# A change to a kernel

A Trainium2 kernel in raw Bass. Each change is traced through the code before it is run; then its result is given, and at the end why.

## The inputs

From the reference program:

~~~python
D_MODEL = 1024
BATCH = 1
SEQ = 256
DEPTH = 1
DEC_BATCH = 8
DEC_SEQ = 8
PAST_LEN = 2048
PAGE_SIZE = 128
H_A = 4
DK_A = 128
DV_A = 128
W_A = H_A * DV_A
CONV_W = 4
CONV_DIM = 2 * H_A * DK_A + W_A
GDN_CHUNK = 64
H_B = 4
DK_B = 64
DV_B = 128
W_B = H_B * DV_B
GK_RANK = 16
GLA_GATE_NORM = 16.0
GLA_CHUNK = 16
N_EXPERTS = 32
TOP_K = 4
D_FF = 1024
SWIGLU_LIMIT = 7.0
SWIGLU_ALPHA = 1.702
MOE_BLOCK = 128
RMS_EPS = 1e-6
IN_SIZES = (CONV_DIM, W_A, H_A, H_A, H_B * DK_B, H_B * DK_B, W_B, W_B, GK_RANK, D_MODEL, D_MODEL)
IN_DIM = sum(IN_SIZES)
kernel_name = "hybrid_gdn_gla_moe_step"
_drawn_inputs = setup_inputs
def setup_inputs(seed: int = 0) -> dict:
    key = jax.random.key(seed)
    ks = jax.random.split(key, 32)
    f32 = jnp.float32
    def nrm(k, shape, scale):
        return jax.random.normal(k, shape, f32) * scale
    L = DEPTH
    dt = jnp.exp(jax.random.uniform(ks[9], (L, H_A), f32, math.log(1e-3), math.log(1e-1)))
    return {
        "x_prompt": nrm(ks[0], (BATCH, SEQ, D_MODEL), 1.0),
        "x_sample": nrm(ks[1], (DEC_BATCH, DEC_SEQ, D_MODEL), 1.0),
        "state_gdn": nrm(ks[2], (L, DEC_BATCH, H_A, DK_A, DV_A), 0.5),
        "state_gdn_conv": nrm(ks[3], (L, DEC_BATCH, CONV_W - 1, CONV_DIM), 1.0),
        "state_gla": nrm(ks[4], (L, DEC_BATCH, H_B, DK_B, DV_B), 0.5),
        "norm1_w": 1.0 + nrm(ks[5], (L, D_MODEL), 0.02),
        "w_in": nrm(ks[6], (L, D_MODEL, IN_DIM), D_MODEL ** -0.5),
        "conv_w": nrm(ks[7], (L, CONV_W, CONV_DIM), CONV_W ** -0.5),
        "a_log": jnp.log(jax.random.uniform(ks[8], (L, H_A), f32, 1.0, 16.0)),
        "dt_bias": dt + jnp.log(-jnp.expm1(-dt)),
        "gdn_norm_w": 1.0 + nrm(ks[10], (L, DV_A), 0.02),
        "gla_gk_up": nrm(ks[11], (L, GK_RANK, H_B * DK_B), GK_RANK ** -0.5),
        "gla_gk_b": nrm(ks[12], (L, H_B * DK_B), 0.01),
        "gla_norm_w": 1.0 + nrm(ks[13], (L, DV_B), 0.02),
        "w_up_a": nrm(ks[14], (L, W_A, D_MODEL), W_A ** -0.5),
        "w_up_b": nrm(ks[15], (L, W_B, D_MODEL), W_B ** -0.5),
        "w_o": nrm(ks[16], (L, D_MODEL, D_MODEL), D_MODEL ** -0.5),
        "norm2_w": 1.0 + nrm(ks[17], (L, D_MODEL), 0.02),
        "w_router": nrm(ks[18], (L, D_MODEL, N_EXPERTS), D_MODEL ** -0.5),
        "b_router": nrm(ks[19], (L, N_EXPERTS), 0.01),
        "w_gate_up": nrm(ks[20], (L, N_EXPERTS, D_MODEL, 2 * D_FF), D_MODEL ** -0.5),
        "b_gate_up": nrm(ks[21], (L, N_EXPERTS, 2 * D_FF), 0.01),
        "w_down": nrm(ks[22], (L, N_EXPERTS, D_FF, D_MODEL), D_FF ** -0.5),
        "b_down": nrm(ks[23], (L, N_EXPERTS, D_MODEL), 0.01),
        "norm_f_w": 1.0 + nrm(ks[24], (D_MODEL,), 0.02),
    }
def setup_inputs(seed=0):
    import zlib
    import numpy as np
    out = dict(_drawn_inputs(seed))
    spreads = {}
    factors = {'gla_gk_b': 8.0, 'b_gate_up': 8.0, 'b_down': 8.0, 'norm_f_w': 2.849}
    for name, (base, spread) in spreads.items():
        noise = np.random.default_rng([zlib.crc32(name.encode()), seed]).standard_normal(out[name].shape)
        drawn = base * np.exp(spread * noise) if base else spread * noise
        out[name] = jnp.asarray(drawn.astype(out[name].dtype))
    for name, factor in factors.items():
        out[name] = (out[name] * factor).astype(out[name].dtype)
    return out
~~~

## The kernel

This version passes the check below. Parts that the changes do not touch are left out, as marked.

~~~python
from contextlib import ExitStack
import concourse.bass as bass
from concourse import mybir
F32 = mybir.dt.float32
U32 = mybir.dt.uint32
I32 = mybir.dt.int32
ALU = mybir.AluOpType
ACT = mybir.ActivationFunctionType
AX_X = mybir.AxisListType.X
D = 1024
KD = D // 128
HEADS = 4
DK_A, DV = 128, 128
DK_B = 64
QKV = 3 * HEADS * 128
QT = QKV // 128
PROMPT, BATCHES, STEPS = 256, 8, 8
TOK = PROMPT + BATCHES * STEPS
# ... lines 19 to 27 left out
SLOTS = 64
# ... lines 29 to 38 left out
GU, CHUNKS = 4, 6
# ... lines 40 to 91 left out
def build(nc, x_prompt, x_sample, state_gdn, state_gdn_conv, state_gla, norm1_w, w_in, conv_w, a_log, dt_bias,
# ... lines 93 to 95 left out
    with ExitStack() as ctx:
        def sb(name, shape, dt=F32):
            return ctx.enter_context(nc.sbuf_tensor(name, shape, dt))
        def sem(name):
            return ctx.enter_context(nc.semaphore(name))
        def flat(t, a, shape):
            n = 1
            for k in shape:
                n *= k
            v = t[:, a:a + n]
            if len(shape) == 1:
                return v
            names = "abcd"[:len(shape)]
            return v.rearrange("p (" + " ".join(names) + ") -> p " + " ".join(names),
                               **dict(zip(names[1:], shape[1:])))
# ... lines 111 to 120 left out
        cat = flat(ring, W1, (QT, CATN))
# ... lines 122 to 145 left out
        xbuf = sb("xbuf", [128, 3 * D])
        x_tm = flat(xbuf, 0, (3, D))
# ... lines 148 to 156 left out
        h2b = sb("h2b", [128, QT * TOK])
        qkv = flat(h2b, 0, (QT, TOK))
        merged = flat(h2b, 0, (2, KD, 128))
        merged_s = flat(h2b, 2 * D, (KD, 64))
        gate_b23 = flat(h2b, KD * TOK, (2, TOK))
        lgp = flat(h2b, QT * TOK - 128, (128,))
# ... lines 163 to 177 left out
        tails = flat(ring, W0 + 768, (QT, 27))
# ... lines 179 to 215 left out
        ident = sb("ident", [128, 128])
        ones = sb("ones", [128, 128])
# ... lines 218 to 231 left out
        bank = [ctx.enter_context(nc.psum_tensor(f"bank{i}", [128, 512], F32)) for i in range(8)]
        xTe = flat(zgb, 0, (KD, 2 * SLOTS))
        pre = flat(zgb, 1024, (2, 512))
        y_sl = flat(hTb, 0, (D,))
        Psel = flat(oABb, 2 * D, (3, 2 * SLOTS))
        Gsel = flat(qkgb, 3 * 512, (3, 2 * SLOTS))
        GTs = flat(hTb, 1024, (TOK,))
        hm = [flat(zgb, 2048, (4, 2, SLOTS)), flat(oABb, 0, (4, 2, SLOTS))]
# ... lines 240 to 244 left out
        h2 = flat(h2b, 0, (2, D))
        h2s = flat(h2b, 2 * D, (512,))
        xs = flat(xbuf, 2 * D, (512,))
        bdn = zgb[0:EXPERTS, D:2 * D]
        b_raw = flat(h2b, 3200, (512,))
        bcol = flat(masks, 0, (4, 128))
        n2b, nfb = oABb[:, 0:D], oABb[:, D:2 * D]
        n2s, nfs = flat(vflat, 1024, (512,)), flat(xbuf, 2 * D + 512, (512,))
# ... lines 253 to 258 stand in the diff
        wfull = [sem(f"wfull{i}") for i in range(MIX + WO)]
# ... lines 260 to 267 stand in the diff
        s_x = [sem(f"x_in{i}") for i in range(3)]
        s_rows, s_small, s_misc, s_state = (sem(n) for n in (
            "rows_in", "small_in", "misc_in", "state_in"))
        s_cst, xl_ready, xg2_ready = sem("cst_in"), sem("xl_ready"), sem("xg2_ready")
        first_ready, moe_zero, s_n2p = sem("first_ready"), sem("moe_zero"), sem("n2p_in")
        wr_ready = sem("wr_ready")
        s_x2, s_bias, s_late = sem("x_again"), sem("expert_bias_in"), sem("late_in")
# ... lines 275 to 305 left out
        def mid(ap2, n):
            return ap2.unsqueeze(1).to_broadcast([ap2.shape[0], n, ap2.shape[1]])
        def last(ap2, n):
            return ap2.unsqueeze(2).to_broadcast([ap2.shape[0], ap2.shape[1], n])
        def full(eng, name):
            b, u = PSUM_USE[name]
            eng.wait_ge(pfull[b], u + 1)
            return bank[b]
# ... lines 314 to 345 left out
        def expert_chunk(e, c):
            w, r, i = (w_gate_up, 256 * c, 2) if c < GU else (w_down, 512 * (c - GU), 4)
# ... lines 348 to 360 left out
        def _(sp):
            for s in range(2):
                sp.dma_start(x_tm[:, s, :], x_prompt[0, 128 * s:128 * s + 128, :]).then_inc(s_x[s], 16)
            sp.dma_start(x_tm[0:64, 2, :], x_sample.rearrange("b t d -> (b t) d")).then_inc(s_x[2], 16)
# ... lines 365 to 371 left out
            for i in range(MIX):
                n = panels[i].shape[1]
                sp.dma_start(slot(i).rearrange("p (k n) -> p k n", k=n), panels[i]).then_inc(wfull[i], 16)
                if i == 0:
# ... lines 376 to 378 left out
                    sp.dma_start(hb[:, 0:4], dt_bias.to_broadcast([128, 4])).then_inc(s_misc, 16)
                    sp.dma_start(hb[:, 4:8], a_log.to_broadcast([128, 4])).then_inc(s_misc, 16)
# ... lines 381 to 384 left out
            sp.dma_start(brt[:, :], b_router.to_broadcast([128, EXPERTS])).then_inc(s_misc, 16)
# ... lines 386 to 406 left out
            for j in (2, 3):
                sp.dma_start(aside_5[j - 1], end_piece(GU + 1)[:, D * j:D * j + D]).then_inc(aside_5_full, 16)
            sp.dma_start(aside_4_half, end_piece(GU)[:, D * 2 + 512:D * 3]).then_inc(aside_half_full, 16)
# ... lines 410 to 413 left out
            sp.dma_start(aside_5[0], end_piece(GU + 1)[:, D:2 * D]).then_inc(aside_5_full, 16)
# ... lines 415 to 419 left out
            for g in range(PIECES + 1, 4 * CHUNKS):
                sp.wait_ge(e_free[g % PIECES], g // PIECES)
                load(g, 0)
            def load_quad(i, final=False):
                first = (i % QUADS) * 4
                for g in range(4 * CHUNKS):
                    p = g % PIECES
                    sp.wait_ge(e_free[p], i * USES + g // PIECES)
                    if final and g == 4 * CHUNKS - 1:
# ... lines 429 to 432 left out
                    elif final and g in (2 * CHUNKS - 2, 2 * CHUNKS - 1):
                        c = g - 2 * CHUNKS + CHUNKS
                        n = 2 * D + 512 if c == GU else D
# ... lines 436 to 444 left out
            sp.dma_start(y_prompt[0, 0:128, :], x_tm[:, 0, :]).then_inc(y_out, 16)
# ... lines 446 to 449 left out
            for f in range(2):
                sp.wait_ge(fin_dve, 3 + f)
                c = slice(512 * f, 512 * f + 512)
                sp.dma_start(y_prompt[0, 128:256, c], x_tm[:, 1, c]).then_inc(y_out, 16)
# ... lines 454 to 456 left out
        def _(pool):
# ... lines 458 to 462 left out
            step(pool.memset(ident[:, :], 0.0))
            select(ident[:, :], ident[:, :], [[-1, 128]], 0, 1, ALU.not_equal, 1.0)
            step(pool.memset(ones[:, :], 1.0), consts)
            select(triu[:, :], ones[:, :], [[1, 128]], 0, -1)
            for i, b in enumerate(LEVELS[1:]):
                v = blk[:, i, :].rearrange("p (n b) -> p n b", b=b)
                o = ones[:, :].rearrange("p (n b) -> p n b", b=b)
# ... lines 470 to 473 left out
            for i in range(7):
                big = blk[:, i, :] if i < 6 else ones[:, :]
                small = blk[:, i - 1, :] if i > 0 else ident[:, :]
# ... lines 477 to 479 left out
            select(pairs[:, :], ident[:, :], [[-1, 128]], 64, 1, ALU.not_equal, 1.0)
# ... lines 481 to 491 left out
            step(pool.tensor_tensor(sel4[:, :], ident[:, 0:24], ident[:, 32:56], ALU.add))
            for g in range(2, 4):
                step(pool.tensor_tensor(sel4[:, :], sel4[:, :], ident[:, 32 * g:32 * g + 24], ALU.add))
            step(pool.tensor_tensor(sel32[:, :], ident[:, 0:32], ident[:, 32:64], ALU.add))
            for g in range(2, 4):
                step(pool.tensor_tensor(sel32[:, :], sel32[:, :], ident[:, 32 * g:32 * g + 32], ALU.add))
# ... lines 498 to 517 left out
            pool.dma_start(x_tm[:, 0:2, :], x_prompt[0].rearrange("(s p) d -> p s d", p=128)).then_inc(s_x2, 16)
# ... lines 519 to 529 left out
            pool.dma_start(n2b, norm2_w.to_broadcast([128, D])).then_inc(s_late, 16)
            for f in range(2):
                r, c = slice(64 * f, 64 * f + 64), slice(512 * f, 512 * f + 512)
                pool.dma_start(n2s[r, :], norm2_w[:, c].to_broadcast([64, 512])).then_inc(s_late, 16)
            full(pool, "lg1")
            step(pool.memset(y_sl, 0.0), moe_zero)
            step(pool.memset(GTs, 0.0), moe_zero)
            pool.wait_ge(h2_ready, 1)
# ... lines 538 to 548 stand in the diff
            seen = []
            def take(name):
                assert psum_order()[len(seen)] == name, (name, psum_order()[len(seen)])
                seen.append(name)
                b, u = PSUM_USE[name]
                if u:
                    pe.wait_ge(pfree[b], u)
                return bank[b]
# ... lines 557 to 568 left out
            def busy(n):
                for _ in range(n):
                    pe.matmul(bank[7][:, 0:128], ones[:, :], ones[:, :], start=True, stop=True)
            pe.wait_ge(consts, 2)
            busy(10)
            for s in range(3):
                if s == 1:
                    pe.wait_ge(s_rows, 16 * 6)
                    o = take("cols")
                    done(pe.transpose(o[:, 0:68], rows[0:68, :], ident[0:68, 0:68]), "cols")
                n = TILE_N[s]
                pe.wait_ge(xs_ready, s + 1)
                for f in range(2):
                    o = take(f"xT{s}{f}")
                    for k in range(4):
                        mm = pe.matmul(o[:, 128 * k:128 * k + n], x_tm[0:n, s, 512 * f + 128 * k:512 * f + 128 * k + 128],
# ... lines 585 to 590 left out
            for t in range(QT):
                panel_in(t // 2)
                done(fm(f"qkv{t}", t // 2, 128 * (t % 2), hT), f"qkv{t}")
                if t == 0:
                    pe.wait_ge(s_cst, 16)
                    o = take("cst")
                    for j in range(QT):
                        mm = pe.transpose(o[:, 24 * j:24 * j + 24], cst_rows[:, 128 * j:128 * j + 128], ident[0:24, 0:24])
# ... lines 599 to 606 left out
            def square_sums(i, src, ready, first):
                o = take(f"nrm{i}")
                for h in range(HEADS):
                    pe.wait_ge(ready, first + h + 1)
                    mm = pe.matmul(o[32 * h:32 * h + 32, 0:TOK], ones[:, 0:32], src[:, h, :], start=True, stop=True)
                done(mm, f"nrm{i}")
            def spread_roots(i, src, ready):
                pe.wait_ge(ready, i + 1)
                for h in range(HEADS):
                    o = take(f"nb{4 * i + h}")
                    done(pe.matmul(o[:, 0:TOK], ones[32 * h:32 * h + 1, :], src[32 * h:32 * h + 1, :], start=True, stop=True),
# ... lines 618 to 621 left out
            def halves(o, lhs, w, start, stop, width=512):
                for f in range(2):
                    mm = pe.matmul(o[64 * f:64 * f + 64, 0:width], lhs, w[f] if isinstance(w, list) else
                                   w[:, width * f:width * f + width], start=start, stop=stop)
                return mm
            def vb(s):
# ... lines 628 to 631 left out
                for k in range(KD if s == 2 else 0):
                    mm = halves(o, hT[:, k, PROMPT:TOK], [panel(P_VB + f, KD)[:, k, :] for f in range(2)], k == 0,
# ... lines 634 to 639 left out
            for i, src in enumerate((oA, oB)):
# ... lines 641 to 680 left out
            for s in range(3):
# ... lines 682 to 684 left out
                lhs = ones[0:n, 0:n] if s < 2 else b8[0:n, 0:n]
# ... lines 686 to 694 left out
            for s in range(3):
                n, a = TILE_N[s], TILE_0[s]
                mm = pe.matmul(o[32:32 + HEADS, a:a + n], beta[0:n, s, :], ident[0:n, 0:n], start=True, stop=True)
# ... lines 698 to 1001 left out
            def place_before(s, o):
                n = TILE_N[s]
                for r in range(0, 128, n):
                    for i, q in enumerate(TILE_ORDER[:TILE_ORDER.index(s)]):
                        pe.matmul(o[r:r + n, 0:EXPERTS], ones[0:TILE_N[q], 0:n], msk[0:TILE_N[q], q, :], start=(i == 0),
# ... lines 1007 to 1013 left out
            def count(s, o):
                return pe.matmul(o[:, 0:EXPERTS], ones[0:TILE_N[s], :], msk[0:TILE_N[s], s, :], start=(s == TILE_ORDER[0]),
                                 stop=(s == TILE_ORDER[-1]))
            def first_tokens(s, f):
                o = p3(bank[FIRST[f]], 4, 2 * SLOTS)
                pe.wait_ge(first_ready, TILE_ORDER.index(s) + 1)
                for k in range(4):
                    c = 256 * (k // 2) + k % 2
                    mm = pe.matmul(o[:, k, :], x_tm[:, s, 512 * f + c:512 * f + c + 255:2], Psel[:, s, :], start=False,
                                   stop=(s == TILE_ORDER[-1]), skip_group_check=True)
                return mm
            def sample_tokens(rows_of, banks):
                for k in range(4):
                    c = 256 * (k // 2) + k % 2
                    for f in range(2):
                        u = slice(64 * f, 64 * f + 64)
                        pe.matmul(p3(bank[banks[f]], 4, 2 * SLOTS)[:, k, :], rows_of[u, c:c + 255:2], Psel[u, 2, :],
                                  start=(k == 0), stop=False, skip_group_check=True)
            def next_tokens(s, f):
                o = p3(bank[7 - f], 4, 2 * SLOTS)
# ... lines 1034 to 1039 left out
            for k in range(KD):
                if k == KD - 1:
                    pe.wait_ge(mrg_ready, KD)
                mm = halves(o, merged_s[:, k, :], wo_slot(k // 2)[:, D * (k % 2):D * (k % 2) + D], k == 0, k == KD - 1)
# ... lines 1044 to 1052 left out
            for j in range(4):
                mm = pe.transpose(o[:, 128 * j:128 * j + 128], b_raw[:, j:512:4], ident[:, :])
# ... lines 1055 to 1096 left out
            def first_weights():
                pe.wait_ge(gate_ready, 3)
                o = take("wT")
                for s in range(3):
                    n, a = TILE_N[s], TILE_0[s]
                    mm = pe.transpose(o[0:EXPERTS, a:a + n], gate_all[0:n, s, 0:EXPERTS], ident[0:n, 0:n])
# ... lines 1103 to 1106 left out
            def turn_gates():
                for s in range(3):
                    n, a = TILE_N[s], TILE_0[s]
                    mm = pe.transpose(bank[0][:, a:a + n], Gsel[0:n, s, :], ident[0:n, 0:n])
                mm.then_inc(gt_full, 1)
            def scatter(j, b, start=True):
                if j < 4:
                    s, f = j // 2, j % 2
                    mm = pe.matmul(bank[b][:, :], GTs[:, TILE_0[s]:TILE_0[s] + 128], y_sl[:, 512 * f:512 * f + 512],
                                   start=start, stop=True)
                else:
                    mm = halves(bank[b], GTs[:, PROMPT:TOK], y_sl, True, True)
                mm.then_inc(sc_full[j], 1)
            def gate_up(x, e, i, between=None, start=False):
                for k in range(KD):
# ... lines 1122 to 1128 left out
                    for q in range(2):
                        mm = halves(bank[PRE[q]], xTe[:, k, SLOTS * x:SLOTS * x + SLOTS],
# ... lines 1131 to 1135 left out
            def turn_pre(q):
                for j in range(4):
                    mm = pe.transpose(bank[FMB[q]][:, 128 * j:128 * j + 128], pre[:, q, j:512:4], ident[:, :])
                mm.then_inc(t_full[q], 1)
            def down_chunk(x, e, i, c, start=False, final=False, aside=False):
                p, u = piece(e, c)
                if start:
                    pe.wait_ge(half_full, 16)
                if final:
                    pe.wait_ge(end_half_full, 16)
                else:
                    pe.wait_ge(e_full[p], i * (16 * USES) + (16 * u + 16))
                if aside and c == GU:
                    pe.wait_ge(aside_half_full, 16)
# ... lines 1150 to 1157 stand in the diff
                    if aside and c == GU and j >= 2:
# ... lines 1159 to 1167 stand in the diff
            def pair(i, h, start, final=False, aside=False):
                n = i * 2 + h
                if start:
                    pe.wait_ge(xg_done, 1)
                else:
                    pe.wait_ge(gtr_done, n + 1)
                    pe.wait_ge(xg_done, n * 2 + 2)
                def scatters(part):
                    if start and part == 0:
                        pe.wait_ge(gtr_done, 1)
                    if part == 0:
                        pe.wait_ge(yt_done, n * 2 + 1)
                    if part == 2:
                        pe.wait_ge(acc_done, n * 5 + 1)
                    for j in ((0, 1), (2, 3), (4,))[part]:
                        scatter(j, SC[j])
                def tokens(part):
                    if part == 0:
                        pe.wait_ge(acc_done, n * 5 + 5)
                        pe.wait_ge(p_ready, n + 1)
                        sample_tokens(h2s, (7, 6))
                    if part == 1:
                        next_tokens(0, 0)
                        next_tokens(1, 0).then_inc(g_full[7], 1)
                    if part == 2:
                        next_tokens(0, 1)
# ... lines 1194 to 1203 stand in the diff
                gate_up(0, 2 * h, i, count_last if start else scatters, start)
                if start:
                    first_weights()
                    freed(pe, "cnt")
                for q in range(2):
                    pe.wait_ge(pre_done[q], n * 2 + 1)
                    turn_pre(q)
                gate_up(1, 2 * h + 1, i, scatters if start else keep_rows if final else tokens)
                if not start and not final:
# ... lines 1213 to 1218 left out
                for c in range(GU, CHUNKS):
                    down_chunk(0, 2 * h, i, c, start and c == GU)
# ... lines 1221 to 1224 left out
                down_chunk(1, 2 * h + 1, i, GU, aside=aside)
                if start:
                    for part in range(3):
                        tokens(part)
# ... lines 1229 to 1231 left out
                down_chunk(1, 2 * h + 1, i, GU + 1, final=final, aside=aside)
# ... lines 1233 to 1244 left out
            for j in LAST:
                scatter(j, SC_END[j], j not in (2, 3))
            pe.wait_ge(fin_sq, 1)
            pe.matmul(bank[1][:, 0:1], pairs[:, :], ss[:, 2:3], start=True, stop=True).then_inc(fin_sum, 1)
        def rms_act(step, src, n, acc, signal, scratch):
            step(nc.scalar.activation(scratch, src, ACT.Square, accum_out=ss[0:n, acc:acc + 1]))
            step(nc.scalar.activation(rs[0:n, acc:acc + 1], ss[0:n, acc:acc + 1], ACT.Sqrt, scale=1.0 / D,
                                      bias=eps[0:n, :]), signal)
        @block.scalar
        def _(act):
# ... lines 1255 to 1262 left out
            for s in range(3):
                n = TILE_N[s]
                act.wait_ge(s_x[s], 16)
                rms_act(step, x_tm[0:n, s, :], n, s, rs_ready, h2b[0:n, 0:D])
# ... lines 1267 to 1282 left out
            for t in range(QT):
                o = full(act, f"qkv{t}")
                step(nc.scalar.copy(cat[:, t, 3:CATS], o[:, 0:PROMPT]))
                v = cat[:, t, CATS:CATN].rearrange("p (b w) -> p b w", w=3 + STEPS)[:, :, 3:]
                free(nc.scalar.copy(v, o[:, PROMPT:TOK].rearrange("p (b w) -> p b w", w=STEPS)), f"qkv{t}")
                if t >= 2:
                    silu_conv(t - 2)
            silu_conv(QT - 2)
            silu_conv(QT - 1)
            o = full(act, "ab")
            free(nc.scalar.copy(abT[:, :], o[:, 0:TOK]), "ab")
            for i, dst in enumerate((oA, oB)):
# ... lines 1295 to 1300 left out
            free(nc.scalar.copy(lrT[:, :], o[0:RANK, 0:TOK]), "lr")
# ... lines 1302 to 1308 left out
            step(A(ek[:, :, :], ek[:, :, :], ACT.Ln, bias=ones[:, 0:1]), la_act)
            act.wait_ge(ab_mid, 1)
            step(A(soft[:, :, :], absu[:, :, :], ACT.Exp, scale=-1.0))
            step(A(soft[:, :, :], soft[:, :, :], ACT.Ln, bias=ones[:, 0:1]))
# ... lines 1313 to 1315 left out
            for t in range(2):
                o = full(act, f"kb{t}")
                free(nc.scalar.copy(kb3[:, t, :], o[:, 0:TOK]), f"kb{t}")
# ... lines 1319 to 1326 left out
            def take_vb(s):
                n = TILE_N[s]
                o = full(act, f"vb{s}")
                if s < 2:
                    free(nc.scalar.copy(vTM[0:n, s, :], o[0:n, :]), f"vb{s}")
                else:
                    step(nc.scalar.copy(vTM[0:64, s, 0:256], o[0:64, 0:256]))
                    free(nc.scalar.copy(vTM[0:64, s, 256:512], o[64:128, 0:256]), f"vb{s}")
# ... lines 1335 to 1340 left out
            free(nc.scalar.copy(gb_rows[0:HEADS], o[0:HEADS, 0:TOK]), "gbr")
            o = full(act, "bbr")
            free(nc.scalar.copy(gb_rows[32:32 + HEADS], o[32:32 + HEADS, 0:TOK]), "bbr")
# ... lines 1344 to 1371 left out
            def gla_rows(s):
                n, a = TILE_N[s], TILE_0[s]
                for r in range(2):
                    o = p3(full(act, f"ob{s}{r}"), 2, 128)
                    free(nc.scalar.copy(oB_r[:, r, :, a:a + n], o[:, :, 0:n]), f"ob{s}{r}")
            for s in range(3):
                n = TILE_N[s]
                o = full(act, f"gT{s}")
                free(nc.scalar.copy(kdG[s][0:n, :], o[0:n, 0:256]), f"gT{s}")
# ... lines 1381 to 1384 left out
            step(nc.scalar.copy(Slp[0:64, :, :], o[0:64, :, 0:128]))
            free(nc.scalar.copy(Slp[64:128, :, :], o[64:128, :, 128:256]), "gs0")
# ... lines 1387 to 1394 left out
            def evac(name, dst, n, w=128):
                o = p3(full(act, name), HEADS, 128)
                free(nc.scalar.copy(dst, o[0:n, :, 0:w]), name)
            for s in range(3):
                n = TILE_N[s]
                o = p3(full(act, f"t2{s}"), HEADS, 64)
                free(nc.scalar.copy(T_[0:n, s, :, :], o[0:n, :, :]), f"t2{s}")
            silu_gate(3)
            for b in LEVELS[1:]:
                for s in range(3):
                    if b in levels_of(s):
                        u = slice(0, TILE_N[s]) if b < 64 else slice(64, 128)
                        o = p3(full(act, f"X{s}{b}"), HEADS, 64)
                        free(nc.scalar.copy(X1[u, s, :, :], o[u, :, :]), f"X{s}{b}")
# ... lines 1409 to 1437 left out
            def first_half(s):
                freed(act, f"wo{s}0")
                square(x_tm[:, s, 0:512], 6 + s)
                step(A(half_ms[:, s:s + 1], ss[:, 6 + s:7 + s], ACT.Identity, scale=1.0 / D, bias=eps[:, :]))
            def second_half(s):
                freed(act, f"wo{s}1")
                square(x_tm[:, s, 512:D], 3 + s)
                step(A(rs[:, 3 + s:4 + s], ss[:, 3 + s:4 + s], ACT.Sqrt, scale=1.0 / D, bias=half_ms[:, s:s + 1]), x2_rs)
            def take_x2(s, f):
                a = TILE_0[s]
                if s == 2:
                    o = p3(full(act, "hT2"), 4, 128)
                    step(nc.scalar.copy(hT[:, 0:4, a:a + 64], o[:, :, 0:64]))
                    free(nc.scalar.copy(hT[:, 4:8, a:a + 64], o[:, :, 64:128]), "hT2")
                else:
                    o = p3(full(act, f"hT{s}{f}"), 4, 128)
                    free(nc.scalar.copy(hT[:, 4 * f:4 * f + 4, a:a + 128], o[:, :, :]), f"hT{s}{f}")
            def take_turned(s):
                n = TILE_N[s]
                o = full(act, f"lp{s}")
                free(nc.scalar.copy(lgp[:, 0:n], o[:, 0:n]), f"lp{s}")
# ... lines 1459 to 1466 left out
            free(A(rs[:, 5:6], o[:, 0:1], ACT.Sqrt, scale=1.0 / D, bias=eps[:, :]), "x2s")
# ... lines 1468 to 1471 left out
            free(nc.scalar.copy(bcol, p3(o, 4, 128)), "bgu")
            take_x2(0, 0)
            take_x2(0, 1)
            for i, s in enumerate(TILE_ORDER):
# ... lines 1476 to 1487 left out
            step(nc.scalar.copy(y_sl[0:EXPERTS, :], bdn), yt_done)
            def link(ins, s, value):
                ins.then_inc(s, 1)
                act.wait_ge(s, value)
            def take_tokens(f, value, done):
                act.wait_ge(g_full[7 - f], value)
                link(nc.scalar.copy(xTe[:, 4 * f:4 * f + 4, :], p3(bank[7 - f], 4, 128)), xg_done, done)
# ... lines 1495 to 1497 left out
            def take_pre(x, n, e, i):
                emptied_piece(e, i, GU - 1)
                link(nc.scalar.copy(pre[:, 0, :], bank[PRE[0]][:, :]), pre_done[0], n * 2 + (x + 1))
            def sigmoid(x, n):
                act.wait_ge(pre_sig, n * 2 + (x + 1))
                link(A(sbuf_[:, :, :, :], gbuf[:, :, :, :], ACT.Sigmoid, scale=ALPHA), sg_ready, n * 2 + (x + 1))
            def take_y(x, n, e, i, final=False):
                emptied_piece(e, i, CHUNKS - 1)
                if final:
                    link(nc.scalar.copy(y_sl[SLOTS * x:SLOTS * x + SLOTS, 0:512], bank[DN[x]][0:64, :]), yt_done,
                         n * 2 + (x + 2))
                for f in range(0 if final else 2):
                    ins = nc.scalar.copy(y_sl[SLOTS * x:SLOTS * x + SLOTS, 512 * f:512 * f + 512],
                                         bank[DN[x]][64 * f:64 * f + 64, :])
                    if f == 0:
                        link(ins, m_act, n * 3 + (x + 2))
                    else:
                        link(ins, yt_done, n * 2 + (x + 2))
            def pair(i, h, start=False, final=False):
                n = i * 2 + h
                link(A(rs[:, 7:8], eps[:, :], ACT.Sigmoid), m_act, n * 3 + 1)
                take_pre(0, n, 2 * h, i)
                if start:
# ... lines 1521 to 1526 stand in the diff
                if not final:
                    take_tokens(0, n + 2, n * 2 + 3)
                if not start:
                    sigmoid(1, n)
                if not final:
                    take_tokens(1, n + 2, n * 2 + 4)
                act.wait_ge(gt_full, n + 1)
                link(nc.scalar.copy(GTs[:, :], bank[0][:, 0:TOK]), gtr_done, n + 2)
                take_y(0, n, 2 * h, i)
                if final:
                    link(A(rs[:, 7:8], eps[:, :], ACT.Sqrt), m_act, n * 3 + 3)
                take_y(1, n, 2 * h + 1, i, final)
# ... lines 1539 to 1545 left out
            for h in range(2):
                pair(end, h, final=h == 1)
# ... lines 1548 to 1550 left out
            rms_act(step, x_tm[:, 0, :], 128, 0, fin_act, zgb[:, 0:D])
            act.wait_ge(fin_sum, 1)
            step(A(rs[:, 2:3], bank[1][:, 0:1], ACT.Sqrt, scale=1.0 / D, bias=eps[:, :]), fin_act)
            for f in range(2):
                act.wait_ge(sc_full[2 + f], end * 2 + 3)
                step(A(zgb[:, 0:512], bank[SC_END[2 + f]][:, :], ACT.Square, accum_out=ss[:, 1 + 5 * f:2 + 5 * f]))
                if f == 0:
                    step(A(half_ms[:, 0:1], ss[:, 1:2], ACT.Identity, scale=1.0 / D, bias=eps[:, :]))
            step(A(rs[:, 1:2], ss[:, 6:7], ACT.Sqrt, scale=1.0 / D, bias=half_ms[:, 0:1]), fin_act)
        @block.vector
        def _(dve):
            step, free = chain(dve, dve_c)
            V = nc.vector
            TTo, TS, STT = V.tensor_tensor, V.tensor_scalar, V.scalar_tensor_tensor
            step(V.memset(kdf[:, :, :], 0.0))
            step(V.memset(w_small[:, :, 24:32], 0.0))
            def rows_scaled(s):
                n = TILE_N[s]
                dve.wait_ge(rs_ready, s + 1)
                step(V.reciprocal(rs[0:n, s:s + 1], rs[0:n, s:s + 1]))
                step(TS(rs_diag[0:n, s, 0:n], ident[0:n, 0:n], rs[0:n, s:s + 1], None, ALU.mult), xs_ready)
# ... lines 1572 to 1579 left out
            step(V.memset(cat[:, :, 0:3], 0.0))
            rows_scaled(1)
            o = full(dve, "cols")
            free(V.tensor_copy(cols[:, 0:68], o[:, 0:68]), "cols")
# ... lines 1584 to 1589 left out
            free(V.tensor_copy(v, o[:, 0:24 * QT].rearrange("p (t b w) -> p t b w", t=QT, w=3)), "cst")
            for t in range(QT):
# ... lines 1592 to 1596 left out
                for j in range(1, 4):
                    step(STT(out=c, in0=cat[:, t, j:j + CONVN], scalar=cols[:, 8 + QT * j + t:9 + QT * j + t], in1=c,
                             op0=ALU.mult, op1=ALU.add), conv_done if j == 3 else None)
            step(V.tensor_copy(tails[:, :, 0:3], cat[:, :, PROMPT:PROMPT + 3]))
            v = cat[:, :, CATS:CATN].rearrange("p t (b w) -> p t b w", w=3 + STEPS)[:, :, :, STEPS:]
            step(V.tensor_copy(tails[:, :, 3:27].rearrange("p t (b w) -> p t b w", w=3), v), tails_ready)
            dve.wait_ge(consts, 3)
            o = full(dve, "abt")
            step(V.tensor_copy(ab[:, 0:2, :], p3(o, 2, 8)))
            free(V.tensor_copy(ab[0:64, 2, :], o[0:64, 16:24]), "abt")
# ... lines 1607 to 1616 left out
            step(V.memset(vTM[64:128, 2, :], 0.0))
            step(V.memset(ATg[64:128, 2, :, :], 0.0))
# ... lines 1619 to 1622 left out
            for t in range(2):
                step(V.tensor_tensor_scan(G3[:, t, :], rst[:, :], eq[:, t, :], 0.0, ALU.mult, ALU.add))
# ... lines 1625 to 1627 left out
            def differences(parts, signal):
                for i, (a, w, b, r) in enumerate(parts):
                    g = blocks(G3, a, w, b)
                    ref = g[:, :, :, r:r + 1].to_broadcast([128, 2, w // b, b])
# ... lines 1632 to 1668 left out
            step(V.reciprocal(beta[:, :, :], beta[:, :, :]), g_ready)
# ... lines 1670 to 1727 left out
            dve.wait_ge(silu_done, QT)
# ... lines 1729 to 1832 left out
            def add_rows(name, s, f):
                o = full(dve, name)
                v = x_tm[:, s, 512 * f:512 * f + 512]
                free(TTo(v, v, o[:, :], ALU.add), name)
            def inverse_rms(s):
# ... lines 1838 to 1841 left out
                step(V.reciprocal(rs[:, 3 + s:4 + s], rs[:, 3 + s:4 + s]))
            def norm_rows(s):
                v, w, out = (x_tm[:, s, :], n2b[:, :], h2[:, s, :]) if s < 2 else (xs, n2s, h2s)
                step(STT(out=out, in0=v, scalar=rs[:, 3 + s:4 + s], in1=w, op0=ALU.mult, op1=ALU.mult),
                     h2_ready if s == 2 else None)
            def top4(s):
# ... lines 1848 to 1850 left out
                step(V.max(rt8[:, s, :], lgt[:, s, :]))
                step(V.max_index(ri8[:, s, :], rt8[:, s, :], lgt[:, s, :]))
                step(V.tensor_copy(rif[:, s, :], ri8[:, s, :]))
                step(TTo(chosen[:, :, :], mid(iota[:, 0:EXPERTS], TOP), last(rif[:, s, 0:TOP], EXPERTS), ALU.is_equal))
                step(V.reduce_sum(msk[:, s, :], chosen[:, :, :].rearrange("p k e -> p e k"), AX_X), mask_ready)
# ... lines 1856 to 1863 left out
            def gates(s):
                dve.wait_ge(route_exp, TILE_ORDER.index(s) + 1)
                step(V.reciprocal(rneg[:, s, 1:2], rneg[:, s, 1:2]))
# ... lines 1867 to 1871 left out
            step(V.memset(gate_all[:, :, :], 0.0))
            step(V.memset(slot_all[:, :, :], -1.0))
# ... lines 1874 to 1888 left out
            free(V.tensor_copy(hT[:, 4:8, 128:256], o), "hT11")
# ... lines 1890 to 1892 left out
            def link(ins, s, value):
                ins.then_inc(s, 1)
                dve.wait_ge(s, value)
            def one_hot(dst, x, col):
                c = slot_all[:, :, bass.ds(col, 1)].to_broadcast([128, 3, SLOTS])
                return TTo(dst[:, :, SLOTS * x:SLOTS * x + SLOTS], mid(iota1[:, :], 3), c, ALU.is_equal)
            dve.wait_ge(s_n2p, 16)
            for f in range(2):
                dve.wait_ge(xt_full[f], 1)
                step(TTo(xTe[:, 4 * f:4 * f + 4, :], p3(bank[FIRST[f]], 4, 128), last(n2p[:, 4 * f:4 * f + 4], 128), ALU.mult),
# ... lines 1903 to 1909 left out
            free(V.reduce_max(cmax[:, 0:1], o[:, 0:EXPERTS], AX_X), "cnt")
            step(TS(cmax[:, 1:1 + ROUNDS], iota[:, 0:ROUNDS], float(SLOTS), cmax[:, 0:1], ALU.mult, ALU.is_lt))
            step(V.reduce_sum(cmax[:, 6:7], cmax[:, 1:1 + ROUNDS], AX_X))
            step(TS(nit[:, 0:1], cmax[:, 6:7], float(QUADS), -1.0, ALU.mult, ALU.add), cnt_ready)
            for s in range(3):
                more = gate_all[:, s, EXPERTS:EXPERTS * ROUNDS].rearrange("p (r e) -> p r e", e=EXPERTS)
                step(V.tensor_copy(more, mid(gate_all[:, s, 0:EXPERTS], ROUNDS - 1)))
# ... lines 1917 to 1920 left out
            def scattered(n, j, b, i):
                dve.wait_ge(sc_full[j], n + 1)
                v = x_tm[:, j // 2, 512 * (j % 2):512 * (j % 2) + 512] if j < 4 else xs
                link(TTo(v, v, bank[b][:, :], ALU.add), acc_done, n * 5 + i)
            def pair(q, hh, start=False, final=False):
                n = q * 2 + hh
                k = [0]
                def inner(ins):
                    k[0] += 1
                    link(ins, m_dve, n * CH + k[0])
                if not final:
# ... lines 1932 to 1934 left out
                    link(one_hot(Psel, 1, n * 2 + 3), p_ready, n + 1)
# ... lines 1936 to 1939 left out
                for y in range(2):
                    inner(one_hot(Gsel, y, n * 2 + y))
                    g = gate_all[:, :, bass.ds(n * 2 + y, 1)].to_broadcast([128, 3, SLOTS])
                    part = Gsel[:, :, SLOTS * y:SLOTS * y + SLOTS]
                    if y == 0:
                        inner(TTo(part, part, g, ALU.mult))
                    else:
                        link(TTo(part, part, g, ALU.mult), gm_ready, n + 1)
                for x in range(2):
                    for j in range(5 if x == start else 0):
                        scattered(n, j, SC[j], j + 1)
                    p, u = piece(2 * hh + x, GU - 1)
                    dve.wait_ge(e_free[p], q * USES + (u + 1))
                    link(V.tensor_copy(pre[:, 1, :], bank[PRE[1]][:, :]), pre_done[1], n * 2 + (x + 1))
                    e = (q % QUADS) * 2 + hh
                    for dst, b, c0 in ((gbuf, FMB[0], 0), (ubuf, FMB[1], 2)):
                        bias = bcol[:, :, bass.ds(e * 8 + (4 * x + c0), 2)]
                        bias = bias.unsqueeze(3).to_broadcast([128, 4, 2, SLOTS])
                        src = bank[b][:, :].rearrange("p (j h t) -> p j h t", j=4, h=2)
                        dve.wait_ge(t_full[b - FMB[0]], n * 2 + (x + 1))
                        inner(TTo(dst[:, :, :, :], src, bias, ALU.add))
                        if c0 == 0:
                            link(TS(gbuf[:, :, :, :], gbuf[:, :, :, :], LIMIT, None, ALU.min), pre_sig, n * 2 + (x + 1))
                    inner(TS(ubuf[:, :, :, :], ubuf[:, :, :, :], LIMIT, -LIMIT, ALU.min, ALU.max))
                    inner(STT(out=ubuf[:, :, :, :], in0=ubuf[:, :, :, :], scalar=1.0, in1=gbuf[:, :, :, :], op0=ALU.add,
# ... lines 1965 to 1970 stand in the diff
            end = dve.value_load(nit[0:1, 0:1], min_val=QUADS - 1, max_val=QUADS * ROUNDS - 1)
            with dve.Fori(1, end) as q:
                for hh in range(2):
                    pair(q, hh)
            for hh in range(2):
                pair(end, hh, final=hh == 1)
            p, u = piece(3, CHUNKS - 1)
            dve.wait_ge(e_free[p], end * USES + (u + 1))
# ... lines 1979 to 1985 stand in the diff
                if s == 1:
                    for f in range(2):
                        c = slice(512 * f, 512 * f + 512)
                        step(STT(out=x_tm[:, 1, c], in0=bank[SC_END[2 + f]][:, :], scalar=rs[:, 1:2], in1=nfb[:, c],
                                 op0=ALU.mult, op1=ALU.mult), fin_dve)
                else:
                    v, w = (x_tm[:, s, :], nfb) if s < 2 else (xs, nfs)
                    step(STT(out=v, in0=v, scalar=rs[:, s:s + 1], in1=w, op0=ALU.mult, op1=ALU.mult), fin_dve)
_INS = ["x_prompt", "x_sample", "state_gdn", "state_gdn_conv", "state_gla", "norm1_w", "w_in", "conv_w", "a_log",
        "dt_bias", "gdn_norm_w", "gla_gk_up", "gla_gk_b", "gla_norm_w", "w_up_a", "w_up_b", "w_o", "norm2_w",
        "w_router", "b_router", "w_gate_up", "b_gate_up", "w_down", "b_down", "norm_f_w"]
_OUTS = [(1, PROMPT, D), (BATCHES, STEPS, D), (1, 1, HEADS, DK_A, DV), (1, 1, 3, QKV), (1, 1, HEADS, DK_B, DV),
         (1, BATCHES, HEADS, DK_A, DV), (1, BATCHES, 3, QKV), (1, BATCHES, HEADS, DK_B, DV)]
def kernel(**inputs):
# ... lines 2000 to 2009 left out
    for i, shape in enumerate(_OUTS):
# ... lines 2011 to 2014 left out
~~~

## The check

Each version is built for the chip and then run in the instruction-level simulator with its race detector on. The run must end, and the outputs must be finite and agree with the reference within bounds. A version can fail by a data race, a semaphore race, a deadlock, NaN or inf, wrong values, a read of memory that it has not written, or a refusal by the build. The simulator fills memory that was never written with NaN and refuses most reads of bytes that still belong to an earlier tile.

## Change 1, to the kernel above

~~~diff
--- before.py
+++ after.py
@@ -253,6 +253,7 @@
         aside_5 = [flat(hTb, 1536, (D,)), oABb[:, D:2 * D], flat(h2b, 2 * D + 512, (D,))]
         aside_4 = [oABb[:, 512:D], flat(vflat, 1024, (512,))]
         aside_4_half = flat(xbuf, 2 * D + 512, (512,))
+        nf_row = flat(h2b, QT * TOK - 256, (256,))
         PRE, FMB, DN, FIRST = (0, 1), (2, 3), (4, 5), (4, 7)
         SC, SC_END = [7, 6, 5, 4, 7], [2, 3, 7, 6, 0]
         LAST = [4, 0, 1, 2, 3]
@@ -260,8 +261,9 @@
         e_full = [sem(f"piece_full{p}") for p in range(PIECES)]
         e_free = [sem(f"piece_free{p}") for p in range(PIECES)]
         half_free, half_full = sem("first_half_free"), sem("first_half_full")
-        aside_5_full, aside_4_full, aside_half_full, aside_read, s_fin = (sem(n) for n in (
-            "aside_second_piece", "aside_first_piece", "aside_first_piece_half", "aside_read", "final_weights_in"))
+        aside_5_full, aside_4_full, aside_half_full, s_fin = (sem(n) for n in (
+            "aside_second_piece", "aside_first_piece", "aside_first_piece_half", "final_weights_in"))
+        nf_spread, nf_act, nf_dve = sem("final_weights_spread"), sem("final_weights_act"), sem("final_weights_dve")
         end_half_full, y_half = sem("last_half_full"), sem("last_result_half")
         pfull = [sem(f"pfull{i}") for i in range(8)]
         pfree = [sem(f"pfree{i}") for i in range(8)]
@@ -538,11 +540,8 @@
             for f in range(2):
                 a = 3 * D + 512 * f
                 pool.dma_start(aside_4[f], end_piece(GU)[:, a:a + 512]).then_inc(aside_4_full, 16)
-            pool.wait_ge(aside_read, 1)
-            pool.dma_start(nfb, norm_f_w.rearrange("(a d) -> a d", a=1).to_broadcast([128, D])).then_inc(s_fin, 16)
-            for f in range(2):
-                r, c = slice(64 * f, 64 * f + 64), slice(512 * f, 512 * f + 512)
-                pool.dma_start(nfs[r, :], norm_f_w.rearrange("(a d) -> a d", a=1)[:, c].to_broadcast([64, 512])
+            for g in range(4):
+                pool.dma_start(nf_row[32 * g:32 * g + 1, :], norm_f_w.rearrange("(a d) -> a d", a=1)[:, 256 * g:256 * g + 256]
                                ).then_inc(s_fin, 16)
         @block.tensor
         def _(pe):
@@ -1150,8 +1149,7 @@
                     pe.wait_ge(aside_4_full, 32)
                 if aside and c == GU + 1:
                     pe.wait_ge(aside_5_full, 48)
-                order = [1, 2, 3, 0] if aside and c == GU + 1 else range(4)
-                for k, j in enumerate(order):
+                for j in range(4):
                     if final and j == 2:
                         pe.wait_ge(e_full[p], i * (16 * USES) + (16 * u + 16))
                     w = chunk(p)[:, D * j:D * j + D]
@@ -1159,9 +1157,7 @@
                         w = [w[:, 0:512], aside_4_half] if j == 2 else aside_4
                     if aside and c == GU + 1 and j >= 1:
                         w = aside_5[j - 1]
-                    mm = halves(bank[DN[x]], hm[x][:, j, c - GU, :], w, c == GU and k == 0, c == CHUNKS - 1 and k == 3)
-                    if aside and c == GU + 1 and k == 2:
-                        mm.then_inc(aside_read, 1)
+                    mm = halves(bank[DN[x]], hm[x][:, j, c - GU, :], w, c == GU and j == 0, c == CHUNKS - 1 and j == 3)
                 mm.then_inc(e_free[p], 1)
             for b in range(8):
                 pe.wait_ge(pfree[b], max(u for nm, (bb, u) in PSUM_USE.items() if bb == b and nm not in ("wT", "cnt")) + 1)
@@ -1194,10 +1190,17 @@
                 def keep_rows(part):
                     if part == 0:
                         pe.wait_ge(acc_done, n * 5 + 5)
-                    if part < 2:
-                        j = 2 + part
-                        pe.matmul(bank[SC_END[j]][:, :], ident[:, :], x_tm[:, 1, 512 * part:512 * part + 512], start=True,
-                                  stop=False)
+                        pe.wait_ge(s_fin, 64)
+                        for g in range(4):
+                            u, c = slice(32 * g, 32 * g + 1), 256 * (g % 2)
+                            mm = pe.matmul(bank[SC_END[2 + g // 2]][:, c:c + 256], ones[u, :], nf_row[u, :], start=True, stop=True)
+                        mm.then_inc(nf_spread, 1)
+                    if part == 2:
+                        pe.wait_ge(nf_act, 2)
+                        pe.wait_ge(nf_dve, 2)
+                        for f in range(2):
+                            pe.matmul(bank[SC_END[2 + f]][:, :], ident[:, :], x_tm[:, 1, 512 * f:512 * f + 512], start=True,
+                                      stop=False)
                 def count_last(part):
                     if part == 0:
                         done(count(1, cnt), "cnt")
@@ -1521,6 +1524,11 @@
                     o = full(act, "wT")
                     link(nc.scalar.copy(GTs[0:EXPERTS, :], o[0:EXPERTS, 0:TOK]), gtr_done, 1)
                 sigmoid(0, n)
+                if final:
+                    act.wait_ge(nf_spread, 1)
+                    b = bank[SC_END[2]]
+                    link(nc.scalar.copy(nfb[:, 0:512], b[:, :]), nf_act, 1)
+                    link(nc.scalar.copy(nfs[0:64, :], b[0:64, :]), nf_act, 2)
                 take_pre(1, n, 2 * h + 1, i)
                 if start:
                     sigmoid(1, n)
@@ -1965,6 +1973,11 @@
                               op1=ALU.mult))
                     dve.wait_ge(sg_ready, n * 2 + (x + 1))
                     link(TTo(hm[x], ubuf[:, :, :, :], sbuf_[:, :, :, :], ALU.mult), hm_ready, n * 2 + (x + 1))
+                    if final and x == 0:
+                        dve.wait_ge(nf_spread, 1)
+                        b = bank[SC_END[3]]
+                        link(V.tensor_copy(nfb[:, 512:D], b[:, :]), nf_dve, 1)
+                        link(V.tensor_copy(nfs[64:128, :], b[64:128, :]), nf_dve, 2)
                 assert k[0] == CH - final, k
             for hh in range(2):
                 pair(0, hh, hh == 0)
@@ -1979,7 +1992,6 @@
             step(V.tensor_copy(y_sl[SLOTS:2 * SLOTS, 512:D], bank[DN[1]][64:128, :]), y_half)
             for i, j in enumerate(LAST[:3]):
                 scattered(end * 2 + 2, j, SC_END[j], i + 1)
-            dve.wait_ge(s_fin, 48)
             for i, s in enumerate((0, 2, 1)):
                 dve.wait_ge(fin_act, i + 1)
                 step(V.reciprocal(rs[:, s:s + 1], rs[:, s:s + 1]))
~~~

### Trace

1. The hunks, in order.
 - `nf_row` is added: h2b columns 3584 to 3840, since `QT * TOK` is 12 * 320 = 3840.
 - Semaphore `aside_read` goes; `nf_spread`, `nf_act`, `nf_dve` come.
 - Pool: the wait on `aside_read` and three broadcast DMAs go; four [1, 256] DMAs into partitions 0, 32, 64, 96 of `nf_row` come, each adding 16 to `s_fin`.
 - PE, `down_chunk`: the order [1, 2, 3, 0] and the `aside_read` increment go; j runs 0 to 3.
 - PE, `keep_rows`: part 0 spreads the row over banks 7 and 6; part 2 waits and issues the two identity matmuls.
 - ACT and DVE, final pair: copies from banks 7 and 6 into `nfb` and `nfs`.
 - DVE tail: `wait_ge(s_fin, 48)` goes.

2. Can the Pool DMA into `nf_row` hit live bytes? Printed tenants of h2b include `h2` 0 to 2048, `h2s` 2048 to 2560, `aside_5[2]` 2560 to 3584, `gate_b23` 2560 to 3200, `b_raw` 3200 to 3712, `lgp` 3712 to 3840. `aside_5[2]` ends exactly where `nf_row` begins. `b_raw` and `lgp` overlap it. Pool first passes `full(pool, "lg1")`, whose matmul reads the last turned logits from `lgp`. `TILE_ORDER` ends in 1, because `count(1, cnt)` is called as the last count. The "bgu" transposes are printed at lines 1052 to 1054 and ACT takes them before `take_x2(0, 0)`, so they precede the logits on PE, whose matmuls complete in order. Both readers have finished by then. The tail of h2b also held `qkv`, long consumed. Other uses of this range stand in lines left out; none is printed.

3. Are the four DMAs complete and legal? Source and destination are both [1, 256] float32. Four increments of 16 give 64, and PE waits `s_fin` at 64, the full total, so an intermediate mixture cannot satisfy it. These four write SBUF only.

4. `down_chunk` without the reordering. For aside and `c == GU`: j = 0 has start true. For `c == GU + 1`, j = 3 has stop true. The condition `c == GU and j == 0` opens the bank once. j = 1, 2, 3 use `aside_5[0..2]`, guarded by 48 on `aside_5_full`. j = 0 reads `chunk(p)`, guarded by `e_full`. The sum only changes order. Nothing still waits on `aside_read`: its sole printed wait was removed with it.

5. Banks 7 and 6 at `keep_rows(0)`. `SC_END[2]` = 7 and `SC_END[3]` = 6. In the final pair n = 2 * end + 1, DVE's x = 0 trip runs `scattered` j = 0..4, whose links bring `acc_done` to n*5+1 .. n*5+5. PE waits for n*5+5, so scatters in 7, 6, 5, 4, 7 are all drained. No reader remains in banks 7 or 6.

6. The four spreading matmuls, by hand:
 - g = 0: `ones[0:1]`, `nf_row[0:1]`, bank 7 columns 0 to 256, all 128 partitions.
 - g = 1: `ones[32:33]`, `nf_row[32:33]`, bank 7 columns 256 to 512, all 128 partitions.
 - g = 2: partition 64, bank 6 columns 0 to 256.
 - g = 3: partition 96, bank 6 columns 256 to 512.
 Operand start partitions match and each starts at a row-tile boundary. Each output fits half a bank, and with start true a later clear touches bits, not data, so the values of g = 0 survive that clearing.

7. Can g = 0 and g = 1 run at once? Each contracts over one row, in row groups 0 and 32. The Trainium skill, "TensorE: Matmul & The Clock Gate", says that matmuls in distinct row groups run concurrently, starting about 4 ns apart, though they end in order. Queue order therefore does not separate their writes. Both write bank 7 and all four quadrants. Does disjointness of columns help? The Trainium skill, "PSUM — Partial Sum Buffer", says two TensorE writes from different row tiles of one tiling mode into one bank and quadrant raise the collision error at four or more fp32 columns, and that software must synchronise them. Here the width is 256. No wait stands between g = 0 and g = 1: the only increment is `mm.then_inc(nf_spread, 1)` after g = 3. The same holds for g = 2 and g = 3 in bank 6.

8. Is that pattern avoided elsewhere? `spread_roots` takes a separately named slot `nb{4 * i + h}` for each row tile, and `sample_tokens` sends rows 0 to 64 to bank 7 and rows 64 to 128 to bank 6. `square_sums` shares one bank, but over column tiles with full rows, which the skill allows. The new loop is the printed place where two different row tiles of one tiling mode share a bank back to back.

9. Overwriting `nfb` and `nfs`. `nfb` is oABb 1024 to 2048, also `aside_5[1]`; `nfs` is also `aside_4_half`. Their PE reads belong to earlier aside chunks, and the copies wait for `nf_spread`, issued later on PE. `hm[1]` occupies oABb 0 to 512 and `Psel` starts at 2048, both outside. Bank 7 gives columns 0 to 512 and bank 6 gives 512 to 1024; `nfs` rows 0 to 64 take the first half and rows 64 to 128 the second, as the removed DMAs did. ACT reads bank 7, DVE bank 6, so those two engines do not meet.

10. Could the waits lock? PE part 0 needs `acc_done`, which DVE raises before its x = 0 work. ACT reaches its copies after `sigmoid(0, n)`, which needs `pre_sig`; that rests on `turn_pre` of x = 0, already issued before `gate_up(1, ...)`. DVE reaches its copies after `hm_ready` of x = 0. Neither needs the rest of `gate_up(1)`. PE part 2 then receives 2 and 2. `nf_act` and `nf_dve` each come from one engine, with a wait after every increment, in the final pair only, so no count repeats in the loop.

11. The removed tail wait. DVE reads ACT's half of `nfb` in the last products. PE waited for `nf_act` 2 before the identity matmuls, and DVE later waits on `sc_full` from scatters issued after them. That chain orders the read. The identity matmuls also follow both copies, so banks 7 and 6 are not overwritten early, and later scatters j = 2, 3 accumulate with start false.

12. Weighing. The row staging, copies, counts and tail order close as far as the printed lines go. The pair g = 0, g = 1 in bank 7, repeated in bank 6, has different row tiles, shared quadrants and no semaphore between, on every run that reaches the final pair. The expected first failure is a PSUM bank conflict between TensorE writes. The remaining doubt is whether the detector models concurrency inside PE; if not, the values look right.

Verdict before the run: it fails with a data race (chance of passing: 21 in 100).

### Result

The version failed with a data race.

~~~text
PsumBankConflict: PSUM bank conflict (core 0): PE WRITE(bank7) and the earlier PE WRITE(bank7) both use PSUM bank 7, partitions 0-31, and nothing orders them: the earlier instruction is PE instruction #3419 and engine PE is only synchronized with PE instructions through #3402. PSUM collision: two Tensor Engine matmuls from different row tiles (stationary operands at SBUF partitions 0 and 32, tiling mode 32x128) write the same PSUM bank quadrant (partitions 0-127 and 0-127) without ordering. The PE array runs different row tiles of one tiling mode concurrently; on trn2 this is NRT error 1004 (PSUM_COLLISION) at 4 or more fp32 columns per matmul and silently wrong sums at 1-2 columns.
Prior Instruction I-3395 :  PE Matmult wait:S[final_weights_in]>=64 out=[dt.float32@bank7_set:[[512, 128], [1, 256]]] in=[dt.float32@h2b_set+3584:[[3840, 1], [1, 256]], dt.float32@ones_set:[[128, 1], [1, 128]]] start_tensor_calc=True stop_tensor_calc=True tile_size=(32, 128) tile_position=(0, 0) 
Current Instruction I-3396 :  PE Matmult out=[dt.float32@bank7_set+256:[[512, 128], [1, 256]]] in=[dt.float32@h2b_set+126464:[[3840, 1], [1, 256]], dt.float32@ones_set+4096:[[128, 1], [1, 128]]] start_tensor_calc=True stop_tensor_calc=True tile_size=(32, 128) tile_position=(32, 0) 
~~~

## Trying a fix

Step 7 found it. I-3395 is g = 0, row tile (0, 0), and I-3396 is g = 1, row tile (32, 0), both writing bank 7. A completion wait must separate them, and likewise g = 2 and g = 3 in bank 6; consumers must count all four.

~~~diff
--- before.py
+++ after.py
@@ -1194,6 +1194,8 @@
                         for g in range(4):
                             u, c = slice(32 * g, 32 * g + 1), 256 * (g % 2)
+                            if g % 2:
+                                pe.wait_ge(nf_spread, g)
                             mm = pe.matmul(bank[SC_END[2 + g // 2]][:, c:c + 256], ones[u, :], nf_row[u, :], start=True, stop=True)
-                        mm.then_inc(nf_spread, 1)
+                            mm.then_inc(nf_spread, 1)
                     if part == 2:
                         pe.wait_ge(nf_act, 2)
@@ -1526,5 +1528,5 @@
                 sigmoid(0, n)
                 if final:
-                    act.wait_ge(nf_spread, 1)
+                    act.wait_ge(nf_spread, 4)
                     b = bank[SC_END[2]]
                     link(nc.scalar.copy(nfb[:, 0:512], b[:, :]), nf_act, 1)
@@ -1975,5 +1977,5 @@
                     link(TTo(hm[x], ubuf[:, :, :, :], sbuf_[:, :, :, :], ALU.mult), hm_ready, n * 2 + (x + 1))
                     if final and x == 0:
-                        dve.wait_ge(nf_spread, 1)
+                        dve.wait_ge(nf_spread, 4)
                         b = bank[SC_END[3]]
                         link(V.tensor_copy(nfb[:, 512:D], b[:, :]), nf_dve, 1)
~~~

g = 1 waits for count 1 and g = 3 for count 3, so each bank's first write has completed before its second. Later increments follow those waits. ACT and DVE wait for 4, the full total of a branch that runs once. PE waits only on matmuls already issued, so no cycle forms. The remaining risk is a second fault in the row staging or the copies, where a left-out tenant of `nf_row` or of the copied ranges could matter. Chance of passing: 82 in 100.

The patched version passed the check.

The run confirms that waits inside `keep_rows(0)` remove the reported conflict and that counts 1, 3 and 4 end without a deadlock; the patched version was not run on a chip. The patch cures the fault and keeps the row staging and the copies. It gives up the overlap of g = 0 with g = 1 and of g = 2 with g = 3. No run tested the bank 6 wait alone.

## Why change 1 failed

The deciding rule is in the Trainium skill, "PSUM — Partial Sum Buffer", and in the message: row tiles of one tiling mode run concurrently, and two of them may not write one bank and quadrant without synchronisation. Before the change, each of these banks received one identity matmul over all 128 rows here, so no second row tile was present.

A chip would be harmed: at 256 fp32 columns, at or above the measured 4, the page gives error 1004. Not run on a chip.

The trace in hindsight. The forecast was right. Step 7 decided it and holds, and the message settles the doubt in step 12 whether the detector models concurrency inside PE. The failing run names only bank 7, so that the bank 6 pair would also have been reported is inferred from the same code pattern; the patched version separates it too. Step 2 has a slip: it calls lines 1052 to 1054 printed, but line 1052 is left out and the transposes stand at 1053 and 1054. Step 2 also rests partly on left-out logit lines, and step 9 on an unprinted choice of which pair is `aside`. The patched version keeps both placements and passed in the simulator, which settles nothing about a chip.

To carry over. When a change issues matmuls from different row tiles of one tiling mode, list the bank and quadrants each writes. Two that share a bank and quadrant need the first one's completion ordered before the second, by a direct wait, an explicit drain or through waits on another engine, even with disjoint columns and in-order issue; otherwise give them separate banks.
